# A change to a kernel

A Trainium2 kernel in raw Bass. Each change is traced through the code before it is run; then its result is given, and at the end why.

## The inputs

From the reference program:

~~~python
D_MODEL = 1024
BATCH = 1
SEQ = 1024
DEPTH = 2
DEC_BATCH = 8
DEC_SEQ = 8
PAST_LEN = 4096
PAGE_SIZE = 128
HEAD_DIM = 64
NSA_HEADS = 12
NSA_KV_HEADS = 2
NSA_GROUP = NSA_HEADS // NSA_KV_HEADS
NSA_WIDTH = NSA_HEADS * HEAD_DIM
NSA_KV_WIDTH = NSA_KV_HEADS * HEAD_DIM
CMP_BLOCK = 64
CMP_HIDDEN = 128
SLC_BLOCK = CMP_BLOCK
SLC_TOPN = 16
WINDOW = 512
Q_CHUNK = 64
FORCED_SCORE = 1e4
XATTN_HEADS = 4
XATTN_WIDTH = XATTN_HEADS * HEAD_DIM
N_MEM = 256
POOL_WINDOWS = (2, 4, 8, 16)
POOL_GROUPS = len(POOL_WINDOWS)
POOL_GROUP_DIM = 192
POOL_WIDTH = POOL_GROUPS * POOL_GROUP_DIM
POOL_STATE = max(POOL_WINDOWS) - 1
MIX_WIDTH = NSA_WIDTH + XATTN_WIDTH
NSA_IN_WIDTH = NSA_WIDTH + 6 * NSA_KV_WIDTH + 3 * NSA_HEADS + XATTN_WIDTH
POOL_IN_WIDTH = POOL_WIDTH + XATTN_WIDTH
D_FF = 2816
CONV_WIDTH = 3
REL_BUCKETS = 32
REL_MAX_DIST = 128
N_NSA_LAYERS = (DEPTH + 1) // 2
N_POOL_LAYERS = DEPTH // 2
EPS = 1e-6
NEG_INF = -1e30
kernel_name = 'nsa_pool_hybrid_decode_step'
~~~

The reference program's inputs, by name, type and shape:

~~~text
x_prompt: float32 [1, 1024, 1024]
x_sample: float32 [8, 8, 1024]
cache_nsa_kv: float32 [1, 320, 128, 4, 2, 64]
cache_nsa_win: float32 [1, 8, 512, 2, 2, 64]
cache_mem_kv: float32 [2, 8, 256, 2, 4, 64]
state_pool: float32 [1, 8, 15, 768]
state_ffn_conv: float32 [2, 8, 2, 5632]
page_table: int32 [8, 32]
mem_prompt: float32 [1, 256, 1024]
rel_bias: float32 [32, 12]
g_mix: float32 [2, 1024]
g_mem: float32 [2, 1024]
g_ffn: float32 [2, 1024]
w_in_nsa: float32 [1, 1024, 1828]
q_gain_nsa: float32 [1, 64]
k_gain_nsa: float32 [1, 64]
cmp_pos: float32 [1, 2, 64, 64]
cmp_w1: float32 [1, 2, 64, 64, 128]
cmp_b1: float32 [1, 2, 128]
cmp_w2: float32 [1, 2, 128, 64]
cmp_b2: float32 [1, 2, 64]
w_in_pool: float32 [1, 1024, 1024]
w_pool_grp: float32 [1, 4, 192, 192]
pool_scale: float32 [1, 768]
w_mem_kv: float32 [2, 1024, 512]
xq_gain: float32 [2, 64]
xk_gain: float32 [2, 64]
w_out: float32 [2, 1024, 1024]
w_up: float32 [2, 1024, 5632]
conv_w: float32 [2, 3, 5632]
conv_b: float32 [2, 5632]
w_down: float32 [2, 2816, 1024]
~~~

## The kernel

This version passes the check below. Parts that the changes do not touch are left out, as marked.

~~~python
from contextlib import ExitStack
import math
import numpy as np
import concourse.bass as bass
from concourse import mybir
F32 = mybir.dt.float32
F32R = mybir.dt.float32r
I32 = mybir.dt.int32
ALU = mybir.AluOpType
ACT = mybir.ActivationFunctionType
X = mybir.AxisListType.X
P = 128
D_MODEL = 1024
KC = D_MODEL // P
SEQ = 1024
B, L = 8, 8
# ... lines 17 to 22 left out
PAGES = PAST // PAGE
HD = 64
G, R = 2, 6
# ... lines 26 to 28 left out
CB = 64
L2 = CB // 2
NCP = SEQ // CB
NCS = PAST // CB
# ... lines 33 to 40 left out
POOLW = (2, 4, 8, 16)
# ... lines 42 to 51 left out
CUT = T // CUTS
# ... lines 53 to 56 left out
RING = 4
# ... lines 58 to 63 left out
CHUNK = -(-TH // P)
# ... lines 65 to 98 left out
        self.nc, self.ctx, self.ins, self.outs = nc, ctx, ins, outs
# ... lines 100 to 102 left out
    def sb(self, ctx, name, shape, dtype=F32):
        self.made += 1
        t = ctx.enter_context(self.nc.sbuf_tensor(f"{name}_{self.made}", shape, dtype))
        self.at[t.name] = self.nc.sbuf_base - 4 * math.prod(shape[1:])
        return t
# ... lines 108 to 130 left out
        _, found = k.nc.values_load_multi_w_load_instructions(
            k.cst["page_table"][0:1, bass.ds(b * PAGES + i * LOOKUP, LOOKUP)], engines=(mybir.EngineType.SP,),
            min_val=0, max_val=k.n_pages - 1, skip_runtime_bounds_check_because="VectorE clamped the table to the pages that exist")
# ... lines 134 to 136 left out
    _, found = k.nc.values_load_multi_w_load_instructions(
        k.cst["page_table"][0:1, b * PAGES + a:b * PAGES + e], engines=(kind,), min_val=0, max_val=k.n_pages - 1,
        skip_runtime_bounds_check_because="VectorE clamped the table to the pages that exist")
# ... lines 140 to 147 left out
def with_banks(k, s, *aps):
    split = (CUTS - 1) * CUT
    full = [ap[:, 0:split].rearrange("p (b n) -> p b n", n=CUT) for ap in aps]
    return ((*full, cut_set(k, s)[:, 0:CUTS - 1, :]),
# ... lines 152 to 165 left out
def bias_views(k, area):
# ... lines 167 to 176 left out
    k.vals = take((2, QT, P))
def load_near_bias(k, eng, loaded):
    src = bass.AP(k.row_dram.tensor, P - 1, [[H * RW - 1, P], [RW, H], [1, 256]])
    eng.dma_start(k.near_bias, src).then_inc(loaded, 16)
class Scaled:
    def __init__(self, k, ctx, x, out, gain, room, loaded=None):
# ... lines 183 to 193 left out
    def act(self, act, between=lambda i: None):
        for i in range(KC):
            if self.loaded and i % 2 == 0:
                act.wait_ge(self.loaded[i // 2], 16)
            act.activation(self.out[0][:, i, :], self.x[:, i, :], ACT.Copy, scale=self.gain[:, i:i + 1]).then_inc(self.rounded, 1)
# ... lines 199 to 204 left out
        for done, cols, src, after in ((self.tail_rooted, slice(SEQ, T), self.tail(), self.tail_summed),
                                       (self.rooted, slice(0, SEQ), self.body(), self.summed)):
# ... lines 207 to 246 left out
class Split:
    def __init__(self, k, ctx, src, out, chunks):
        self.src, self.out, self.chunks = src, out, chunks
        self.rounded = k.sem(ctx, "rounded")
        self.split = k.sem(ctx, "split")
    def act(self, act):
        for rows, i in self.chunks:
            act.activation(self.out[0][0:rows, i, :], self.src[0:rows, i, :], ACT.Copy).then_inc(self.rounded, 1)
    def dve(self, dve):
        for n, (rows, i) in enumerate(self.chunks):
# ... lines 257 to 264 left out
    def __init__(self, k, ctx, name, cols, over=None):
# ... lines 266 to 292 left out
        for s, (src, cols) in enumerate(following):
# ... lines 294 to 300 left out
        only = only or range(len(terms))
# ... lines 302 to 321 left out
def project(k, name, w, w_src, n, terms, make_tokens, read, following=(), late_load=None, next_w=None, part_following=True, norm=None):
    cols = len(terms) * P
    with ExitStack() as ctx:
# ... lines 325 to 330 left out
        def _(sp):
            def late(first, end):
                for m in range(first, end):
# ... lines 334 to 420 left out
def first_stage(k, ctx, w, x, x_loaded, parts, z, gain, clamped, rows_loaded):
# ... lines 422 to 488 left out
        src = k.ins["mem"].rearrange("k p t -> p k t")
# ... lines 490 to 581 left out
    def _(act):
# ... lines 583 to 586 left out
        def round_memory(layer, h):
            for i in range(h * HALF, (h + 1) * HALF):
                act.activation(mem_high[layer][:, i, :], mem[:, i, :], ACT.Copy, scale=c["g_mem"][:, layer, i:i + 1]).then_inc(mem_rounded, 1)
        def round_weights(layer, h):
            act.wait_ge(w_loaded[2 * layer + h], 16)
            act.activation(w_high[layer][:, half(h), :], mem_w[:, half(h), :], ACT.Copy).then_inc(w_rounded, 1)
# ... lines 593 to 606 left out
        for dst, src in ((rms[:, :], total), (rms_token[:, :], total_by_token)):
# ... lines 608 to 694 left out
def front(k, z, zs, spare, comp_k, comp_v, w1, gates, rows_loaded):
    nc, c = k.nc, k.cst
    HN = 2 * NORMED
    OWN = NCP // 2
# ... lines 699 to 705 left out
    with ExitStack() as ctx:
# ... lines 707 to 709 left out
        rows = [page_rows(spare),
                k.sb(ctx, "cmp_rows", [P, PAGES + OWN, row_len])[:, :, :]]
# ... lines 712 to 714 left out
        head_rstd = comp_v[:, :, :].rearrange("p b n -> p (b n)")[0:HN, 0:T]
# ... lines 716 to 718 left out
        kc = k.sb(ctx, "cmp_keys", [P, B * NCS + NCP])
        sq, rms = (rows[0][:, 4 * x:4 * x + 4, :].rearrange("p a n -> p (a n)")[:, 0:B * NCS + NCP] for x in range(2))
# ... lines 721 to 755 left out
        key_sums = k.ps[:, 4:6, :].rearrange("p b n -> p (b n)")[:, 0:B * NCS + NCP]
# ... lines 757 to 764 left out
        def key_cols(b):
            return slice(b * NCS, b * NCS + (NCS if b < B else NCP))
# ... lines 767 to 806 left out
        def _(pe):
# ... lines 808 to 838 left out
            def second(b):
# ... lines 840 to 843 left out
                n = NCS if b < B else NCP
# ... lines 845 to 863 left out
                if i >= 2:
                    pe.wait_ge(values_copied, i - 1)
                for t in range(4):
                    at = (4 * (i % 2) + t) * P
                    last = pe.transpose(k.ps[:, 6 + i % 2, t * P:(t + 1) * P], z[:, Z_VS + i // 2, at:at + P], c["ident"][:, :])
                last.then_inc(values_turned, 1)
            pe.wait_ge(w_loaded, 32)
            pe.wait_ge(pos_placed, 1)
            hidden_layer(0)
            pe.wait_ge(gates_on, 1)
            for t in range(QT):
                last = pe.transpose(k.ps[:, 2 + 5 * (t // 4), (t % 4) * P:(t % 4 + 1) * P], z[:, Z_GATE, t * P:(t + 1) * P], c["ident"][:, :])
            last.then_inc(gates_turned, 1)
            pe.wait_ge(spread_rounded, 1)
            for b in range(1, B):
                if b == 1:
                    pe.wait_ge(head_split, 1)
                if b == B - 1:
                    pe.wait_ge(own_written, 2 * G)
                hidden_layer(b, range((b - 1) * 5, b * 5) if b < 3 else ())
                if 3 <= b < 3 + 2 * G:
                    own_move(b - 3)
                if b == 1:
                    pe.wait_ge(gates_copied, 1)
                second(b - 1)
            turn_values(0)
            turn_values(1)
            second(B - 1)
            turn_values(2)
            turn_values(3)
            second(B)
            pe.wait_ge(squared, 1)
            for a, w in ((0, B * NCS), (B * NCS, NCP)):
                last = pe.matmul(key_sums[:, a:a + w], c["halves"][:, :], sq[:, a:a + w], start=True, stop=True)
# ... lines 898 to 903 stand in the diff
            dve.wait_ge(head_rooted, 1)
            dve.reciprocal(head_rstd, head_rstd).then_inc(head_inverted, 1)
            dve.wait_ge(hidden, 1)
            dve.tensor_tensor(bias[:, 0:2], k.ps[:, 0, 0:2 * WIDE].rearrange("p (k n) -> p k n", k=2)[:, :, QP],
                              c["cmp_b1"][:, :], ALU.add).then_inc(bias_ready, 1)
            dve.wait_ge(gates_turned, 1)
            for half in range(2):
                turned_gates = k.ps[:, 2 + 5 * half, :].rearrange("p (t n) -> p t n", t=QB)
                for branch, j in enumerate((1, 2, 0)):
                    last = dve.tensor_copy(gates[:, QB * half:QB * half + QB, :, :, branch].rearrange("p t r g -> p t g r"),
                                           turned_gates[:, :, 32 * j:32 * j + H].rearrange("p t (g r) -> p t g r", g=G))
            last.then_inc(gates_copied, 1)
            dve.wait_ge(head_rounded, 1)
            dve.tensor_tensor(rstd_parts[0:HN, 1, :], head_rstd, rstd_parts[0:HN, 0, :].bitcast(F32), ALU.subtract).then_inc(head_split, 1)
            def scale(u):
                m, a, cols = units[u]
                dve.wait_ge(spread, u + 1)
                dve.scalar_tensor_tensor(out=z[:, m, a:a + cols], in0=z[:, m, a:a + cols], scalar=c["gains"][:, m:m + 1],
                                         in1=k.ps[:, 4 + u % 3, 0:cols], op0=ALU.mult, op1=ALU.mult).then_inc(normed, 1)
            def finish(b):
                n = NCS if b < B else NCP
                dve.wait_ge(mapped, b + 1)
                dve.tensor_scalar(kc[:, key_cols(b)], mapped_keys(b, n), c["cmp_b2k"][:, 0:1], None, ALU.add)
                dve.tensor_tensor(comp_v[0:n, b, :], mapped_values(b, n), c["cmp_b2v"][0:n, :], ALU.add).then_inc(finished, 1)
            for b in range(1, B):
                if b < 3:
                    for u in range((b - 1) * SPREAD_IN, b * SPREAD_IN):
                        scale(u)
                elif b < 3 + 2 * G:
                    kv, g = (b - 3) // G, (b - 3) % G
                    ov = rows[1][:, PAGES:PAGES + OWN, :].rearrange("p a (k l g c) -> p k g l a c", k=2, l=L2, g=G)[:, kv, g, :, :, :]
                    dve.wait_ge(own_moved, b - 2)
                    dve.tensor_copy(ov, k.ps[:, 7, :].rearrange("p (a c l) -> p l a c", l=L2, c=2)).then_inc(own_written, 1)
                finish(b - 1)
            def copy_values(i):
                dve.wait_ge(hidden, B)
                dve.wait_ge(values_turned, i + 1)
                dve.tensor_copy(k.vals[:, i // 2, 4 * (i % 2):4 * (i % 2) + 4, :],
                                k.ps[:, 6 + i % 2, :].rearrange("p (t n) -> p t n", t=4)).then_inc(values_copied, 1)
            copy_values(0)
            copy_values(1)
            finish(B - 1)
            finish(B)
            dve.drain()
            dve.tensor_tensor(sq[:, :], kc[:, :], kc[:, :], ALU.mult).then_inc(squared, 1)
            copy_values(2)
            copy_values(3)
            dve.wait_ge(rooted, 1)
            dve.reciprocal(rms[:, :], rms[:, :])
            dve.drain()
            of_samples, of_prompt = slice(0, B * NCS), key_cols(B)
            dve.wait_ge(samples_kept, 1)
            dve.scalar_tensor_tensor(out=z[:, Z_KS - 1, T - NCP:T], in0=kc[:, of_prompt], scalar=c["gains"][:, Z_KS:Z_KS + 1],
# ... lines 957 to 960 left out
        def _(act):
# ... lines 962 to 972 left out
            act.activation(z[:, Z_GATE, :], z[:, Z_GATE, :], ACT.Sigmoid).then_inc(gates_on, 1)
            act.wait_ge(head_inverted, 1)
            act.wait_ge(parts_cleared, 1)
            act.activation(rstd_parts[0:HN, 0, :], head_rstd, ACT.Copy).then_inc(head_rounded, 1)
            act.wait_ge(bias_ready, 1)
            for b in range(B):
                cols = QP if b < B - 1 else WIDE
                act.wait_ge(hidden, b + 1)
                if b >= 2:
                    act.wait_ge(mapped, b - 1)
                for kv in range(2):
                    last = act.activation(hid[:, b % 2, kv, 0:cols].rearrange("p (g a c) -> p a g c", g=G, c=2),
                                          hidden_bank(b, kv, cols).rearrange("p (a g c) -> p a g c", g=G, c=2), ACT.Gelu_apprx_tanh, bias=bias[:, kv:kv + 1])
                last.then_inc(active, 1)
                if b + 2 < B:
                    load_half(b + 2)
            act.wait_ge(summed, 1)
            act.activation(rms[:, :], key_sums, ACT.Sqrt, bias=c["norm_bias"][:, Z_KS:Z_KS + 1],
                           scale=c["norm_scale"][:, Z_KS:Z_KS + 1]).then_inc(rooted, 1)
def prompt_attention(k, z, gates, area, comp_k, comp_v, mix):
    nc, c = k.nc, k.cst
    WK = WINDOW + P
    CUTW = 3 * P
    NEAR = 2 * P
    SMALL = 4 * P
    RING = 3
    PERIODS = [(i, x) for i in range(R) for x in range(QT // 2)]
    NP = len(PERIODS)
    AHEAD = 3
    SB, TB = 4, 2
    units = [(i, t) for i, x in PERIODS for t in (x, QT - 1 - x)]
    UN = len(units)
    with ExitStack() as ctx:
        sel_small = k.sb(ctx, "logits_selected_small", [P, RING, G, SMALL])
# ... lines 1007 to 1013 stand in the diff
        coef = k.sb(ctx, "coefficients", [P, 2 * RING, G * 3])
        pt = k.sb(ctx, "probs_turned", [P, 4, 512])
        flat_z = z[:, :, :].rearrange("p a n -> p (a n)")
        def thirds(zt):
            third = zt[:, Z_KC:Z_GATE, :].rearrange("p a n -> p (a n)")
            return (third[:, 0:G * SEQ].rearrange("p (g n) -> p g n", g=G),
                    third[:, G * SEQ:G * (SEQ + WK)].rearrange("p (g n) -> p g n", g=G))
# ... lines 1021 to 1027 stand in the diff
        stored = k.sem(ctx, "windows_stored")
        tails_loaded = k.sem(ctx, "bias_tails_loaded")
        scored = k.sem(ctx, "scored")
        taken = k.sem(ctx, "scores_taken")
        biased = k.sem(ctx, "biased")
        exped = k.sem(ctx, "exped")
        ident_rounded = k.sem(ctx, "identity_rounded")
        scaled = k.sem(ctx, "probs_scaled")
        turned = k.sem(ctx, "turned")
        copied = k.sem(ctx, "turned_copied")
        valued = k.sem(ctx, "valued")
        placed = k.sem(ctx, "outputs_placed")
        block = ctx.enter_context(nc.Block())
        def slot(u):
            return u // 2 % RING * 2 + u % 2
        def selected(u):
            s = u // 2 % RING
            if u % 2 == 0:
                return sel_small[:, s, :, :]
            return sel_large[:, s, :, :] if s < RING - 1 else third_sel
        def window(u):
            s = u // 2 % RING
            if u % 2 == 0:
                return win_small[:, s, :, :]
            return win_large[:, s, :, :] if s < RING - 1 else third_win
        def to_turn(u, what):
            s = u // 2 % RING
            if what == "c":
                return turn_lc[:, slot(u), :, :]
            if u % 2 == 0:
                return (turn_sel_small if what == "s" else turn_win_small)[:, s, :, :]
            if s < RING - 1:
                return (turn_sel_large if what == "s" else turn_win_large)[:, s, :, :]
            return turn_third_sel if what == "s" else turn_third_win
# ... lines 1062 to 1064 left out
        def group_list(u):
            t = units[u][1]
            first = 0 if u % 2 == 0 else t - 4
            every = [("s", y * P, y) for y in range(t + 1)]
            every += [("w", (y - first) * P, y) for y in range(first, t + 1)]
            every += [("c", 0, 0)]
            return [(u, every[y:y + 2]) for y in range(0, len(every), 2)]
        groups, ends = [], []
        for u in range(UN):
            groups += group_list(u)
            ends.append(len(groups))
        NGR = len(groups)
        NB = -(-NGR // 2)
        def phase_list(x):
            wl, ws = (QT - x) * P, (x + 1) * P
            first = wl - WK
            recent = ("large", ("keys", Z_KW, first, first + CUTW), [("edge", "w", 0, 0, P, 0), ("far", "w", P, P, CUTW - P, 1)])
            nearest = ("large", ("both", wl - NEAR, wl), [("near", "s", 0, wl - NEAR, NEAR, 2), ("near", "w", NEAR, CUTW, NEAR, 2)])
            oldest = min(CUTW, wl - NEAR) if x == 3 else {0: 2, 1: 1, 2: 2}[x] * P
            old = ("large", ("blocks", oldest), [("blocks", "c", 0, 0, NCP, 0), ("far", "s", NCP, 0, oldest, 0)])
# ... lines 1085 to 1088 left out
            blocks = [("blocks", "c", 0, 0, NCP, 0)]
            if x == 0:
                small = [("small", ("blocks and both", ws), blocks + causal("s", NCP) + causal("w", 2 * NCP + ws))]
            elif x < 3:
                small = [("small", ("blocks", ws), blocks + causal("s", NCP)), ("small", ("keys", Z_KW, 0, ws), causal("w", 0))]
# ... lines 1094 to 1097 left out
        base = [sum(len(lists[q]) for q in range(p)) for p in range(NP + 1)]
# ... lines 1099 to 1111 left out
        def out(u):
            return k.ps[:, 6 + u % 2, 0:P]
        def turned_bank(a):
            return k.ps[:, SB + a % TB, :]
# ... lines 1116 to 1129 left out
        def _(pe):
            def moving(d, what):
                kind, *at = what
                behind_blocks = Z_KS * T - NCP
                if kind == "keys":
                    return z[d, at[0], at[1]:at[2]], at[2] - at[1]
                if kind == "both":
                    return z[d, Z_KS:Z_KS + 2, at[0]:at[1]], 2 * (at[1] - at[0])
                if kind == "blocks":
                    return flat_z[d, behind_blocks:behind_blocks + NCP + at[0]], NCP + at[0]
                return (flat_z[d, behind_blocks:behind_blocks + 2 * T].rearrange("p (s n) -> p s n", s=2)[:, :, 0:NCP + at[0]],
                        2 * (NCP + at[0]))
            def score(p, f):
                i, x = PERIODS[p]
                at = base[p] + f
                if at >= SB // G:
                    pe.wait_ge(taken, G * (at - SB // G + 1))
                query, what, _ = lists[p][f]
                t = x if query == "small" else QT - 1 - x
                for g in range(G):
                    d = group_rows(g)
                    keys, n = moving(d, what)
                    out_at = bank(at, g)[:, 0:n]
                    if "both" in what[0]:
                        out_at = out_at.rearrange("p (s n) -> p s n", s=2)
                    last = pe.matmul(out_at, z[d, i, t * P:(t + 1) * P], keys, start=True, stop=True)
                if f == 0 and x == 3:
                    for g in range(G):
                        d = group_rows(g)
                        last = pe.matmul(bank(at, g)[:, CUTW:CUTW + NCP], z[d, i, x * P:(x + 1) * P], flat_z[d, Z_KS * T - NCP:Z_KS * T], start=True, stop=True)
                last.then_inc(scored, 1)
            def turn(a):
                if a >= NGR:
                    return
                u, group = groups[a]
                if a == 0 or groups[a - 1][0] != u:
                    pe.wait_ge(scaled, u + 1)
# ... lines 1167 to 1176 stand in the diff
                    return
                u, group = groups[a]
                pe.wait_ge(copied, a + 1)
                first = a == 0 or groups[a - 1][0] != u
                if first and u >= 2:
                    pe.wait_ge(placed, u - 1)
# ... lines 1183 to 1190 stand in the diff
            for p, f in [(0, f) for f in range(len(lists[0]))] + [(1, f) for f in range(AHEAD)]:
                score(p, f)
            pe.wait_ge(ident_rounded, 1)
            for j in range(-1, NB):
                if j >= 0:
                    for p, f in places.get(2 * j, ()):
                        score(p, f)
                turn(2 * j + 2)
                turn(2 * j + 3)
                if j >= 0:
                    for p, f in places.get(2 * j + 1, ()):
                        score(p, f)
                    values(2 * j)
                    values(2 * j + 1)
# ... lines 1205 to 1210 stand in the diff
                return k.near_bias[:, h, :]
            def far(h, n):
                return k.near_bias[:, h, 0:1].broadcast_to([P, n])
            def take(dst, src, bias, u, which, x):
                return dve.tensor_tensor_reduce(dst, src, bias, 1.0, LOWEST, ALU.add, ALU.max, mx[:, slot(u), which, x:x + 1])
            def blocks(u, at, g, col):
                i, t = units[u]
                return take(lc[:, slot(u), g, :], bank(at, g)[:, col:col + NCP], k.block_bias[:, i + g * R, 16 - 2 * t:32 - 2 * t], u, g * 3 + 2, 0)
            def lower(u):
                s = slot(u)
                dve.drain()
                dve.tensor_reduce(nmx[:, s, :], mx[:, s, :, :], X, ALU.max)
                dve.drain()
                dve.tensor_scalar(nmx[:, s, :], nmx[:, s, :], -1.0, None, ALU.mult)
                dve.drain()
                dve.tensor_tensor(lc[:, s, :, :], lc[:, s, :, :], nmx[:, s, 2:6:3].rearrange("p (g o) -> p g o", o=1).broadcast_to([P, G, NCP]),
                                  ALU.add).then_inc(biased, 1)
            def phase(p, f):
                at = base[p] + f
                small, large = 2 * p, 2 * p + 1
                i, x = PERIODS[p]
                dve.wait_ge(scored, at + 1)
                if f == 0:
                    if p == 2:
                        dve.wait_ge(rows_stored, 16)
                    if x < 2:
                        dve.memset(mx[:, slot(small), :, 1], LOWEST)
                        dve.drain()
                    elif x == 3:
                        dve.memset(mx[:, slot(large), 0:6:3, 1], LOWEST)
                        dve.drain()
                query, _, takes = lists[p][f]
                u = small if query == "small" else large
                for g in range(G):
                    h = i + g * R
                    b = bank(at, g)
                    for bias, branch, col, dst_at, n, piece in takes:
                        if bias == "blocks":
                            last = blocks(u, at, g, col)
                        else:
                            dst = selected(u) if branch == "s" else window(u)
                            add = {"near": near(h)[:, NEAR - n:NEAR] if n <= NEAR else None, "far": far(h, n), "edge": k.edge_bias[:, h, :]}[bias]
                            last = take(dst[:, g, dst_at:dst_at + n], b[:, col:col + n], add, u, g * 3 + (branch == "w"), piece)
                    if f == 0 and x == 3:
                        last = blocks(small, at, g, CUTW)
# ... lines 1256 to 1260 left out
            def weigh(u):
# ... lines 1262 to 1264 left out
                dve.tensor_reduce(sums[:, s, 2:6:3], lc[:, s, :, :], X, ALU.add)
# ... lines 1266 to 1270 left out
                dve.tensor_tensor(lc[:, s, :, :], lc[:, s, :, :], coef[:, s, 2:6:3].rearrange("p (g o) -> p g o", o=1).broadcast_to([P, G, NCP]), ALU.mult)
                if t == 0:
                    dve.drain()
                    dve.tensor_tensor(lc[:, s, :, :], lc[:, s, :, :],
                                      c["block_mask"][:, 16:32].rearrange("p (g n) -> p g n", g=1).broadcast_to([P, G, NCP]), ALU.mult)
# ... lines 1276 to 1291 left out
                        phase(p + 2, f)
                    if p + 1 < NP and f in (1, 3):
                        weigh(2 * p + 2 + f // 2)
            dve.wait_ge(tails_loaded, 16 * 2 * L)
            tail, far_ = k.row_tail, k.row_far[:, 0:1]
            dve.tensor_copy(k.row_blocks[:, 0:NCS - 2], far_.broadcast_to([ROWS, NCS - 2]))
            dve.tensor_copy(k.row_blocks[:, NCS - 2:NCS - 1], tail[:, 63:64])
            dve.tensor_copy(k.row_blocks[:, NCS - 1:NCS], tail[:, 127:128])
            dve.memset(k.row_select[:, NCS - 2:NBS], 0.0)
            dve.tensor_copy(k.row_select[:, 0:NCS - 2], far_.broadcast_to([ROWS, NCS - 2]))
            dve.tensor_copy(k.row_window[:, 0:WINDOW - P], far_.broadcast_to([ROWS, WINDOW - P]))
            dve.tensor_copy(k.row_window[:, WINDOW - P:WINDOW + L], tail[:, :])
            dve.drain()
            dve.tensor_tensor(k.row_window[:, 0:L], k.row_window[:, 0:L], c["win_mask"][:, :], ALU.add)
        @block.scalar
        def _(act):
            def exponentials(u):
                s = slot(u)
                ws, ww = widths(u)
                def sel(g):
                    v = selected(u)[:, g, 0:ws]
                    act.activation(v, v, ACT.Exp, bias=nmx[:, s, g * 3:g * 3 + 1], accum_out=sums[:, s, g * 3:g * 3 + 1])
                def win(g):
                    v = window(u)[:, g, 0:ww]
                    act.activation(v, v, ACT.Exp, bias=nmx[:, s, g * 3 + 1:g * 3 + 2], accum_out=sums[:, s, g * 3 + 1:g * 3 + 2])
                def step(x):
                    if x == 0:
                        act.wait_ge(biased, u + 1)
                    if x < 4:
                        (sel, win)[x % 2](x // 2)
                    else:
                        act.activation(lc[:, s, :, :], lc[:, s, :, :], ACT.Exp)
                        act.drain().then_inc(exped, 1)
                return step
# ... lines 1326 to 1337 stand in the diff
                act.activation(mix[:, i, t * P:(t + 1) * P], out(u), ACT.Copy).then_inc(placed, 1)
            for u in range(3):
                step = exponentials(u)
                for x in range(STEPS):
                    step(x)
            at = 0
            for p in range(NP):
                count = ends[2 * p + 1] - at
                ahead = [exponentials(u) for u in (2 * p + 3, 2 * p + 4) if u < UN]
                total = STEPS * len(ahead)
                for r in range(count):
                    a = at + r
                    copy(a)
                    if a - 3 in [e - 1 for e in ends]:
                        place(ends.index(a - 2))
                    later = 0 if p else 4
                    first, end = (total * max(0, y - later) // (count - later) for y in (r, r + 1))
                    for x in range(first, end):
                        ahead[x // STEPS](x % STEPS)
                at += count
            for u in range(UN):
                if ends[u] - 1 + 3 >= NGR:
                    place(u)
BUFFERS = 3
FREED = 8
class Past:
    def __init__(self, k, ctx, spare):
        self.kv = [spare.rearrange("p a n -> p (a n)")[:, 0:PAGES * 2 * P].rearrange("p (a n) -> p a n", a=PAGES)]
        self.kv += [k.sb(ctx, f"past_rows{s}", [P, PAGES, 2 * P])[:, :, :] for s in range(1, 2)]
        self.wk = k.sb(ctx, "window_keys", [P, 2, WINDOW])
        self.wv = k.sb(ctx, "window_values", [P, 2, 4, P])
        self.loaded = [k.sem(ctx, f"past_loaded{s}") for s in range(BUFFERS)]
    def load(self, k, sp, b, win_valued=None, pages_read=None):
        s = b % BUFFERS
# ... lines 1372 to 1383 left out
def sample_attention(k, octx, zs, comp_k, comp_v, mix, past, spare, past_spare, first, following):
# ... lines 1385 to 1389 left out
    CHUNK = 512
# ... lines 1391 to 1397 left out
    with ExitStack() as ctx:
# ... lines 1399 to 1410 left out
        lc = in_spare(ROWS, B, NCS)
# ... lines 1412 to 1416 left out
        negt = comp_v[0:ROWS, 0:B, :]
# ... lines 1418 to 1434 left out
        pt = constants_then_probs[:, :].rearrange("p (s x n) -> p s x n", s=3, x=5)
# ... lines 1436 to 1459 left out
        copied = [k.sem(ctx, f"turned_copied{x}") for x in range(2)]
# ... lines 1461 to 1479 left out
        def _(sp):
            for dst, name in ((sum_heads, "sum_heads"), (spread_heads, "spread_heads")):
                sp.dma_start(dst, k.ins[name]).then_inc(c_loaded, 16)
            for b in range(first, B):
# ... lines 1484 to 1488 left out
        def _(pe):
# ... lines 1490 to 1509 left out
            for b in range(B):
                last = pe.matmul(k.ps[:, 2, 0:NCS], sum_heads[:, (B - 1 - b) * GL:(B - 1 - b) * GL + P], lc[:, b, :],
                                 start=b == 0, stop=b == B - 1)
            last.then_inc(imp_summed, 1)
            for b in range(B):
                last = pe.transpose(k.ps[0:NCS, 3 * (b // 4), (b % 4) * ROWS:(b % 4 + 1) * ROWS], lc[:, b, :], ident[0:ROWS, 0:ROWS])
# ... lines 1516 to 1518 left out
            for b in range(B):
                last = pe.matmul(blocks_out(b // 4)[:, b % 4, :], lct[:, b, :], comp_v[0:NCS, b, :], start=True, stop=True)
# ... lines 1521 to 1534 left out
            def turn(b, n):
# ... lines 1536 to 1540 left out
                pe.wait_ge(copied[at % 2], at // 2) if at >= 2 else None
                for x, (what, col, w, _) in enumerate(turn_groups[n]):
                    src = ls[b % 2] if what == "s" else lw[0:ROWS, b % 2, :]
                    last = pe.transpose(k.ps[0:w, 4 + at % 2, x * ROWS:(x + 1) * ROWS], src[:, col:col + w], ident[0:ROWS, 0:ROWS])
                last.then_inc(turned, 1)
            def values(b, n):
# ... lines 1547 to 1550 left out
                pe.wait_ge(copied[at % 2], at // 2 + 1)
                for x, (what, _, w, tile) in enumerate(turn_groups[n]):
                    if what == "w":
                        out, end = outputs(b, 0), 4
                        mv = past.wv[:, b % 2, tile, :] if tile < end else newv[:, b, 1, :]
                    else:
                        out, end = outputs(b, 1), PAGES
                        mv = past.kv[s][:, tile, P:2 * P] if tile < end else newv[:, b, 0, :]
                    last = pe.matmul(out, pt[0:w, at % 3, x, :], mv, start=tile == 0, stop=tile == end)
# ... lines 1560 to 1589 left out
        def copy(eng, b, n):
            at = b * NG + n
            eng.wait_ge(turned, at + 1)
            group = turn_groups[n]
            full = sum(w == P for _, _, w, _ in group)
            for rows, a, e in ((P, 0, full), (L, full, len(group))):
                if a < e:
                    dst = pt[0:rows, at % 3, a:e, :]
                    src = k.ps[0:rows, 4 + at % 2, a * ROWS:e * ROWS].rearrange("p (a n) -> p a n", a=e - a)
                    last = eng.activation(dst, src, ACT.Copy) if eng is nc.scalar else eng.tensor_copy(dst, src)
            last.then_inc(copied[at % 2], 1)
        @block.scalar
        def _(act):
            act.wait_ge(blocks_lowered, 1)
            act.activation(lc[:, :, :], lc[:, :, :], ACT.Exp).then_inc(blocks_exped, 1)
            act.wait_ge(newv_turned, 1)
            for x in range(4):
                last = act.activation(newv[:, 2 * x:2 * x + 2, :, :], k.ps[0:L, 4 + x, :].rearrange("p (b v n) -> p b v n", b=2, v=2), ACT.Copy)
            last.then_inc(newv_copied, 1)
            act.wait_ge(blocks_turned, 1)
            for x in range(2):
                last = act.activation(lct[:, 4 * x:4 * x + 4, :], k.ps[0:NCS, 3 * x, 0:4 * ROWS].rearrange("p (b n) -> p b n", b=4), ACT.Copy)
# ... lines 1612 to 1642 left out
        def _(dve):
# ... lines 1644 to 1655 left out
            dve.tensor_tensor(lc[:, :, :], block_scores(), k.row_blocks[:, :].rearrange("p (o n) -> p o n", o=1).broadcast_to([ROWS, B, NCS]), ALU.add)
            dve.drain()
            dve.tensor_reduce(mm[:, :], lc[:, :, :], X, ALU.max)
            dve.drain()
            dve.tensor_tensor(lc[:, :, :], lc[:, :, :], mm[:, :].rearrange("p (b o) -> p b o", o=1).broadcast_to([ROWS, B, NCS]),
# ... lines 1661 to 1668 left out
            dve.tensor_reduce(bs[:, :], lc[:, :, :], X, ALU.add)
# ... lines 1670 to 1672 left out
            dve.tensor_tensor(lc[:, :, :], lc[:, :, :], bs[:, :].rearrange("p (b o) -> p b o", o=1).broadcast_to([ROWS, B, NCS]),
# ... lines 1674 to 1766 left out
def memory_attention(k, layer, xq, mix_out, past=None, ahead=0, reload=None):
# ... lines 1768 to 1770 left out
    with ExitStack() as ctx:
        keys = k.sb(ctx, "sample_mem_keys", [P, B, 2, NMEM])
        vals = k.sb(ctx, "sample_mem_values", [P, B, 2, 2 * P])
# ... lines 1774 to 1778 left out
        pt = k.sb(ctx, "mem_probs_turned", [P, 4, 512])
        o = k.sb(ctx, "mem_out", [P, 2, 2 * P])
        turn_pr, turn_o = (k.moved_by_bits(name, t) for name, t in (("mem_probs", pr), ("mem_out", o)))
        ident_r = k.sb(ctx, "ident_rounded", [P, P], F32R)
# ... lines 1783 to 1798 left out
        def _(sp):
            sp.dma_start(keys[:], k.ins["cmem_k"][layer].rearrange("b p n -> p b n").rearrange("p b (c n) -> p b c n", c=2)).then_inc(loaded, 16)
            sp.dma_start(vals[:], k.ins["cmem_v"][layer].rearrange("b p n -> p b n").rearrange("p b (c n) -> p b c n", c=2)).then_inc(loaded, 16)
# ... lines 1802 to 1816 left out
        def _(pe):
# ... lines 1818 to 1839 left out
            def turn(n, x):
# ... lines 1841 to 1848 left out
                for y in range(4 if n < QT else 2):
                    last = pe.transpose(k.ps[:, 4 + x, y * P:(y + 1) * P].bitcast(F32R), turn_pr[:, n % 2, (4 * x + y) * P:(4 * x + y + 1) * P], ident_r[:, :])
                last.then_inc(turned, 1)
            def values(n, x):
# ... lines 1853 to 1858 left out
                if n < QT:
                    for hh in range(2):
                        h = head_at(2 * x + hh)
                        for mt in range(2):
                            last = pe.matmul(k.ps[:, VALUES, h * HD:(h + 1) * HD], pt[:, s, (2 * hh + mt) * P:(2 * hh + mt + 1) * P],
                                             k.mem_v[:, layer, mt, h * HD:(h + 1) * HD], start=mt == 0, stop=mt == 1)
                else:
                    for xx in range(NB4):
                        b = (n - QT) * NB4 + xx
                        for mt in range(2):
                            last = pe.matmul(k.ps[32 * xx:32 * xx + 32, VALUES, 0:2 * P], pt[:, s, mt * P + 32 * xx:mt * P + 32 * xx + 32],
                                             vals[:, b, mt, :], start=mt == 0, stop=mt == 1)
                if x + 1 == halves_of(n):
                    last.then_inc(valued, 1)
            def turn_back(n):
# ... lines 1874 to 1876 left out
                for ch in range(2):
                    last = pe.transpose(k.ps[:, BACK, ch * P:(ch + 1) * P].bitcast(F32R), turn_o[:, n % 2, ch * P:(ch + 1) * P], ident_r[:, :])
# ... lines 1879 to 1895 left out
        def _(dve):
# ... lines 1897 to 1906 left out
            def copy_first(n):
# ... lines 1908 to 1915 left out
                dve.tensor_copy(pt[:, 2 * (n % 2), 0:w], k.ps[:, 4, 0:w]).then_inc(first_copied, 1)
# ... lines 1917 to 1926 left out
            dve.tensor_copy(ident_r[:, :], c["ident"][:, :]).then_inc(ident_rounded, 1)
# ... lines 1928 to 1942 left out
        def _(act):
            def place(n):
                act.wait_ge(back, n + 1)
                if n < QT:
                    last = act.activation(mix_out[:, :, n * P:(n + 1) * P], k.ps[:, BACK, 0:2 * P].rearrange("p (c n) -> p c n", c=2), ACT.Copy)
                else:
                    for h in range(XH):
# ... lines 1950 to 1952 left out
                        last = act.activation(samples(mix_out[rows, h // 2, :])[:, b0:b0 + NB4, :], src, ACT.Copy)
# ... lines 1954 to 1966 left out
            def copy_second(n):
# ... lines 1968 to 1972 left out
                act.activation(pt[:, 2 * (n % 2) + 1, :], k.ps[:, 5, :], ACT.Copy).then_inc(second_copied, 1)
# ... lines 1974 to 1982 left out
def pooled_input(k, w, w_src, x, x_saved, mix, xn, following):
# ... lines 1984 to 1986 left out
    groups = len(POOLW)
# ... lines 1988 to 1993 left out
    with ExitStack() as ctx:
# ... lines 1995 to 2042 left out
        def windows(ch):
            return (POOLW[ch],) if ch < groups else POOLW[2 * (ch - groups):2 * (ch - groups) + 2]
# ... lines 2045 to 2087 left out
        def _(pe):
# ... lines 2089 to 2093 left out
            def group(n):
                m = order[n]
                x_ = m // 2 if m < groups else m - groups
                of = [2 * x_, 2 * x_ + 1, groups + x_] if m >= groups else [m, groups + x_]
# ... lines 2098 to 2128 left out
            group(0)
            group(1)
            head_sum(0)
            head_sum(1)
            group(2)
            pe.wait_ge(rooted, 1)
            head_sum(2)
            group(3)
# ... lines 2137 to 2139 left out
            group(4)
# ... lines 2141 to 2144 left out
            group(5)
# ... lines 2146 to 2228 left out
        def _(act):
# ... lines 2230 to 2232 left out
            def round_high(n):
                act.wait_ge(done, n + 1)
                act.activation(parts_of(n)[0], pooled[n], ACT.Copy).then_inc(rounded, 1)
            def out(n):
                m = order[n]
                act.wait_ge(multiplied, n + 1)
                act.activation(in_cuts(mix[:, m, :]), cut_set(k, n % 2), ACT.Copy, scale=c["pool_scale"][:, m:m + 1]).then_inc(scaled, 1)
# ... lines 2240 to 2246 left out
            for n, ch in enumerate(order):
# ... lines 2248 to 2250 left out
                act.activation(es[:, :, 0:PST], state[:, ch, :].rearrange("p (b n) -> p b n", b=B), ACT.Copy).then_inc(state_placed, 1)
                act.wait_ge(placed, n + 1)
                act.wait_ge(state_placed, n + 1)
                act.activation(tails[:, ch, 0:PST], ep[:, SEQ:EP], ACT.Copy)
                act.activation(tails[:, ch, PST:].rearrange("p (b n) -> p b n", b=B), es[:, :, L:ES], ACT.Copy).then_inc(tailed, 1)
# ... lines 2256 to 2274 left out
class FeedForwardSpace:
    def __init__(self, k, ctx, layer, space, x):
# ... lines 2277 to 2298 left out
        self.ring_high = place("weight_blocks_high", [RING, KH * P], F32R, offset=space_at + 2 * 4 * KC * P)
        self.ring_low = place("weight_blocks_low", [RING, KH * P], F32R, offset=space_at + 4 * 4 * KC * P)
# ... lines 2301 to 2313 left out
    def ring(self, n, cols):
        s = (n + (1 if self.layer == 0 else 0)) % RING
# ... lines 2316 to 2318 left out
    def round_first(self, act, w, loaded, blocks):
        for n in blocks:
            act.wait_ge(w.loaded[n % 2], loaded)
            act.activation(self.ring(n, KH * P)[0], self.first_block(w, n), ACT.Copy).then_inc(self.w_rounded, 1)
    def split_first(self, pool, w, loaded, blocks):
        for n in blocks:
# ... lines 2325 to 2342 left out
    def scale(self, act, m):
        return act.activation(self.channel(m), self.tokens(m), ACT.Copy, scale=self.gain[:, m:m + 1])
    def accumulate(self, dve, m):
        dve.drain()
        first = self.channel(0) if m == 1 else self.sum_of_squares
        dve.tensor_tensor(self.sum_of_squares, first, self.channel(m), ALU.add).then_inc(self.accumulated, 1)
    def sum_over_channels(self, pe, src, first):
        for h in range(2):
            for t in range(CHUNK):
                rows = min(P, TH - t * P)
                last = pe.matmul(self.k.ps[0:rows, 7, h * CHUNK + t:h * CHUNK + t + 1], src[:, h, t * P:t * P + rows], self.k.cst["ones"][:, 0:1],
                                 start=first and h == 0 and t == 0, stop=not first, skip_group_check=True)
        return last
def feed_forward(k, layer, f, w, x, space, following=(), next_w=None, result=None, saved=None):
    nc, c = k.nc, k.cst
    PER = KC // 2
    starts = [2 * sum(PAIRS[:p]) for p in range(len(PAIRS))]
# ... lines 2360 to 2363 left out
    with ExitStack() as ctx:
# ... lines 2365 to 2395 left out
        copied = k.sem(ctx, "products_copied")
# ... lines 2397 to 2483 left out
        def wait_read(eng, q, what):
            if q < 0:
                return
            if q == 0:
                eng.wait_ge(copied, ("C11", "C21", "C12", "C22").index(what) + 1)
            elif q >= FC:
                eng.wait_ge(x_added, place_of(q, ("V1", "C11", "V2", "V5", "C22", "C12", "C21").index(what)) - BLOCKS * LAST + 1)
            elif what in ("V1", "V2", "V5", "C21"):
                early = {(LAST, "V1"): -1, (LEAD, "C21"): 1}.get((q, what), 0)
                eng.wait_ge(copied, 4 * q + ("V1", "V2", "V5", "C21").index(what) + 1 + early)
            else:
                eng.wait_ge(added, 3 * (q - 1) + ("C11", "C22", "C12").index(what) + 1)
# ... lines 2496 to 2634 left out
        def _(pe):
# ... lines 2636 to 2682 left out
            def product(q, j):
# ... lines 2684 to 2693 left out
                first = j in (0, 1, 3)
                for kk in range(n):
                    at = slice(kk * P, (kk + 1) * P)
                    for z, (a, b) in enumerate(((wh, high), (wh, low), (wl, high))):
                        for piece in range(2):
                            last = pe.matmul(out[:, piece, :], a[:, at], b[:, kk, piece * HP:(piece + 1) * HP],
                                             start=first and kk == 0 and z == 0, stop=kk == n - 1 and z == 2,
# ... lines 2701 to 2706 left out
        def _(act):
            def round_weights(n):
# ... lines 2709 to 2720 left out
                act.activation(ring(q, j)[0], block_source(q, j), ACT.Copy).then_inc(w_rounded, 1)
            def round_rows(t, rows):
                src, (high, _) = FIRST[t]
                act.activation(high[:, rows, :], src[:, rows, :], ACT.Copy).then_inc(rounded, 1)
            def round_sum(j):
# ... lines 2726 to 2728 left out
                act.activation(up_block(j)[0], UP_RAW[j], ACT.Copy).then_inc(up_rounded, 1)
            def copy_first(what):
                n = ("C11", "C21", "C12", "C22").index(what)
                wait_product(act, 0, 2 + n % 2 + 4 * (n // 2))
                act.activation(in_two(ext[:, n % 2, 2 + n // 2 * TH:2 + n // 2 * TH + TH]), k.ps[:, 2 * n:2 * n + 2, 0:HP], ACT.Copy).then_inc(copied, 1)
            def copy(q, what):
                j, s = {"V1": (0, 0), "V2": (2, 1), "V5": (3, 0)}[what]
                wait_product(act, q, j)
                if (q, what) == (1, "V2"):
                    act.wait_ge(w_summed, sums_by_pool(1) + 4)
                if what == "V5":
                    wait_read(act, q, "C11")
                else:
                    wait_read(act, q - 1, "C22" if what == "V1" else "C12")
                act.activation(in_two(v[:, s, :]), bank(q, "E" if what == "V5" else "A"), ACT.Copy).then_inc(copied, 1)
            def last_quadrant(q):
                wait_product(act, q, BLOCKS - 1)
                act.wait_ge(gated, q)
                act.activation(in_two(ext[:, 1, 2:2 + TH]), bank(q, "A"), ACT.Copy).then_inc(copied, 1)
            def edges(q, av):
# ... lines 2749 to 2751 left out
                act.activation(es[:, :, 0:2], conv_state[:, ch, :].rearrange("p (b n) -> p b n", b=B), ACT.Copy)
                act.activation(es[:, :, 2:2 + L], products, ACT.Copy)
                act.activation(tails[:, ch, 0:2], ext[:, av, SEQ:SEQ + 2], ACT.Copy)
                act.activation(tails[:, ch, 2:].rearrange("p (b n) -> p b n", b=B), products[:, :, L - 2:L], ACT.Copy)
# ... lines 2756 to 2776 left out
            def round_gated(p, j):
# ... lines 2778 to 2782 left out
                act.activation(down_block(p, j)[0], gated_raw(p, j), ACT.Copy).then_inc(d_rounded, 1)
# ... lines 2784 to 2817 left out
            for n in range(2, BLOCKS * (FC - 1)):
# ... lines 2819 to 2827 left out
                round_weights(n + RING)
# ... lines 2829 to 2840 left out
            for p in range(len(PAIRS)):
                for i in range(PER * BLOCKS):
                    round_weights(BLOCKS * (FC - 1 + p * PER) + i + RING)
# ... lines 2844 to 2854 left out
        def _(dve):
# ... lines 2856 to 2861 left out
            full = (CHUNK - 1) * P
            for h in range(2):
                dve.tensor_tensor(spread[:, h, 0:full].rearrange("p (a n) -> p a n", n=P),
                                  c["ident"][:, :].rearrange("p (o n) -> p o n", o=1).broadcast_to([P, CHUNK - 1, P]),
                                  root[:, h, 0:CHUNK - 1].rearrange("p (a o) -> p a o", o=1).broadcast_to([P, CHUNK - 1, P]), ALU.mult)
                dve.tensor_scalar(spread[:, h, full:TH], c["ident"][:, 0:TH - full], root[:, h, CHUNK - 1:CHUNK], None, ALU.mult).then_inc(inverted, 1)
# ... lines 2868 to 2927 left out
            def place(q, what):
                j, copy, s, out = {"C11": (1, "V1", 0, ext[:, 0, 2:2 + TH]), "C22": (4, "V5", 0, ext[:, 1, 2 + TH:2 + TE]),
                                   "C12": (5, "V2", 1, ext[:, 0, 2 + TH:2 + TE])}[what]
                wait_product(dve, q, j)
                wait_read(dve, q, copy)
                dve.tensor_tensor(in_two(out), bank(q, "BAE"[("C11", "C22", "C12").index(what)]), in_two(v[:, s, :]), ALU.add).then_inc(added, 1)
# ... lines 2934 to 3057 left out
def decoder(nc, ins, outs, n_pages):
    with ExitStack() as ctx:
# ... lines 3060 to 3089 left out
        with ExitStack() as l0:
            comp_k = k.sb(l0, "compressed_keys", [P, B + 1, NCS])
            comp_v = k.sb(l0, "compressed_values", [P, B + 1, P])
# ... lines 3093 to 3107 left out
            with ExitStack() as n:
# ... lines 3109 to 3111 left out
                front(k, z, zs, mix, comp_k, comp_v, area, gates, rows_loaded)
                prompt_attention(k, z, gates, area, comp_k, comp_v, mix)
# ... lines 3114 to 3116 left out
            w0 = sample_attention(k, o0, zs, comp_k, comp_v, mix, past, z[:, Z_XQ:, :], past_spare, 2, first_two(ins["w_out0"], KC * P))
# ... lines 3118 to 3141 left out
def pool_channels():
    groups = range(len(POOLW))
    at = np.concatenate([g * PG + np.arange(P) for g in groups] + [g * PG + np.arange(P, PG) for g in groups])
    return at, np.array(POOLW)[at // PG]
def shape_constants():
# ... lines 3147 to 3155 left out
    rows = np.arange(ROWS)
# ... lines 3157 to 3178 left out
    out["head_scale"] = np.stack([np.repeat(scale[:NORMED], 2), np.full(2 * NORMED, scale[0])], 1).astype(f)
    out["head_bias"] = np.stack([np.repeat(bias[:NORMED], 2), np.full(2 * NORMED, bias[0])], 1).astype(f)
# ... lines 3181 to 3190 left out
def lay_out(a):
# ... lines 3192 to 3202 left out
    d["relx"] = np.concatenate([a["rel_bias"], np.full((1, H), NEG, f)], 0)
# ... lines 3204 to 3279 left out
    rows = np.stack([o["rows"][:, at[s], :].T.reshape(T, G, HD) for s in range(6)], 1)
# ... lines 3281 to 3294 left out
~~~

## The check

Each version is built for the chip and then run in the instruction-level simulator with its race detector on. The run must end, and the outputs must be finite and agree with the reference within bounds. A version can fail by a data race, a semaphore race, a deadlock, NaN or inf, wrong values, a read of memory that it has not written, or a refusal by the build. The simulator fills memory that was never written with NaN and refuses most reads of bytes that still belong to an earlier tile. The race detector takes semaphore waits and drains, with what follows from them, as order. Queue order serves between TensorE's matmuls and transposes, except in the row-tile case below; on another engine it does not order a compute instruction's write after an earlier compute instruction's read, whatever the distance. It also counts as data races, when nothing orders them, two engines on one PSUM bank and 32-partition quadrant, reads included; two matmuls from different row tiles of one tiling mode into one bank and quadrant; and two Pool instructions in which different Q7 cores both read or both write the same 16 partitions, the cores being counted from each operand's start partition. A wait on an engine's compute instruction covers its earlier compute instructions. Most reads of SBUF or PSUM bytes last written under another tensor's name are refused, padding included.

## Change 1, to the kernel above

~~~diff
--- before.py
+++ after.py
@@ -898,6 +898,7 @@
             last.then_inc(summed, 1)
         @block.vector
         def _(dve):
+            dve.memset(comp_v[:, B, :], 0.0)
             dve.wait_ge(c_loaded, 16 * len(COMPRESSION))
             dve.tensor_copy(rows[0][:, PAGES, :].rearrange("p (n c) -> p n c", c=2 * G),
                             c["cmp_pos"][:, :, :].rearrange("p k (l o) -> p (k l) o", o=1).broadcast_to([P, 2 * L2, 2 * G])).then_inc(pos_placed, 1)
@@ -1007,7 +1008,8 @@
         win_small = k.sb(ctx, "logits_window_small", [P, RING, G, SMALL])
         sel_large = k.sb(ctx, "logits_selected_large", [P, RING - 1, G, SEQ])
         win_large = k.sb(ctx, "logits_window_large", [P, RING - 1, G, WK])
-        lc = k.sb(ctx, "logits_blocks", [P, 2 * RING, G, NCP])
+        whole_lc = k.sb(ctx, "logits_blocks", [P, 2 * RING, G, P])
+        lc = whole_lc[:, :, :, 0:NCP]
         mx = k.sb(ctx, "maxima", [P, 2 * RING, G * 3, 3])
         nmx = k.sb(ctx, "negated_maxima", [P, 2 * RING, G * 3])
         sums = k.sb(ctx, "sums", [P, 2 * RING, G * 3])
@@ -1021,7 +1023,7 @@
         third_sel, third_win = thirds(z)
         turn_sel_small, turn_win_small, turn_sel_large, turn_win_large, turn_lc = (
             k.moved_by_bits(name, t) for name, t in (("selected_small", sel_small), ("window_small", win_small), ("selected_large", sel_large),
-                                                   ("window_large", win_large), ("blocks", lc)))
+                                                   ("window_large", win_large), ("blocks", whole_lc)))
         turn_third_sel, turn_third_win = thirds(k.moved_by_bits("z", z))
         ident_r = k.sb(ctx, "ident_rounded", [P, P], F32R)
         rows_stored = k.sem(ctx, "rows_stored")
@@ -1167,10 +1169,10 @@
                 if a >= TB:
                     pe.wait_ge(copied, a - TB + 1)
                 for y, (what, col, _) in enumerate(group):
-                    src, w = to_turn(u, what), NCP if what == "c" else P
+                    src = to_turn(u, what)
                     for g in range(G):
                         at_col = (2 * y + g) * P
-                        last = pe.transpose(turned_bank(a)[0:w, at_col:at_col + P].bitcast(F32R), src[:, g, col:col + w], ident_r[:, :])
+                        last = pe.transpose(turned_bank(a)[:, at_col:at_col + P].bitcast(F32R), src[:, g, col:col + P], ident_r[:, :])
                 last.then_inc(turned, 1)
             def values(a):
                 if a >= NGR:
@@ -1183,8 +1185,8 @@
                 for y, (what, _, tile) in enumerate(group):
                     for g in range(G):
                         d = group_rows(g)
-                        w, v = {"s": (P, k.vals[:, 0, tile, d]), "w": (P, k.vals[:, 1, tile, d]), "c": (NCP, comp_v[0:NCP, B, d])}[what]
-                        last = pe.matmul(out(u)[d, :], v, pt[0:w, a % 4, (2 * y + g) * P:(2 * y + g + 1) * P],
+                        v = {"s": k.vals[:, 0, tile, d], "w": k.vals[:, 1, tile, d], "c": comp_v[:, B, d]}[what]
+                        last = pe.matmul(out(u)[d, :], v, pt[:, a % 4, (2 * y + g) * P:(2 * y + g + 1) * P],
                                          start=first and y == 0, stop=what == "c")
                 if group[-1][0] == "c":
                     last.then_inc(valued, 1)
@@ -1205,6 +1207,7 @@
         @block.vector
         def _(dve):
             dve.memset(mx[:], LOWEST)
+            dve.memset(whole_lc[:], 0.0)
             dve.tensor_copy(ident_r[:, :], c["ident"][:, :]).then_inc(ident_rounded, 1)
             dve.drain()
             def near(h):
@@ -1326,12 +1329,8 @@
             STEPS = 5
             def copy(a):
                 act.wait_ge(turned, a + 1)
-                group = groups[a][1]
-                full = sum(what != "c" for what, _, _ in group) * 2 * P
-                for rows, first, end in ((P, 0, full), (NCP, full, len(group) * 2 * P)):
-                    if first < end:
-                        last = act.activation(pt[0:rows, a % 4, first:end], turned_bank(a)[0:rows, first:end], ACT.Copy)
-                last.then_inc(copied, 1)
+                n = len(groups[a][1]) * 2 * P
+                act.activation(pt[:, a % 4, 0:n], turned_bank(a)[:, 0:n], ACT.Copy).then_inc(copied, 1)
             def place(u):
                 i, t = units[u]
                 act.wait_ge(valued, u + 1)
~~~

### Trace

**Step 1. Hunks in order.**
- `front`, vector: a new first instruction `dve.memset(comp_v[:, B, :], 0.0)` on SBUF, 128 partitions, the last 128 columns of `comp_v`. No semaphore.
- `prompt_attention`: `lc` becomes a 16-column view of `whole_lc`, `[P, 6, 2, 128]`.
- `turn_lc` is now built from `whole_lc`.
- `turn`: block transposes take 128 columns and write 128 PSUM rows (banks 4 and 5).
- `values`: block matmuls contract over 128 rows of `comp_v[:, B, d]` and `pt`.
- Vector start: `dve.memset(whole_lc[:], 0.0)`.
- `copy`: one ACT copy per group, still one increment of `copied`.

**Step 2. The widened logits.** Per partition, `lc` was 6·2·16·4 = 768 B and `whole_lc` is 6·2·128·4 = 6144 B, a growth of 5376 B. The total of the live allocations cannot be formed, because `z`, the constants and the areas are declared in omitted lines. The kernel borrows `z` for a third slot, which hints at tight space, but no sum follows from the printed lines.

**Step 3. Who writes the padding, and when?** `dve.memset(whole_lc[:], 0.0)` is followed by the `ident_r` copy with `.then_inc(ident_rounded, 1)`, then `dve.drain()`. Later DVE writes, `take(lc[:, slot(u), g, :], ...)`, come after that drain. PE executes `pe.wait_ge(ident_rounded, 1)` before `turn(0)`, and the wait covers the earlier memset. ACT's `Exp` on `lc` waits for `biased`, which DVE raises after the drain. The bytes carry the name of `whole_lc`, as `lc` is only a view of it. Columns 16 to 127 stay 0: `blocks`, `lower`, the `Exp` and `weigh` all use the 16-column view. This access is ordered on every side.

**Step 4. Transposes and copies.** For a group with a block tile, such as unit 0 with t = 0, the list is s, w, c, giving groups of 2 and 1 entries. Group 1 has n = 1·2·128 = 256: two transposes fill columns 0:128 and 128:256 on 128 partitions, and the copy reads exactly 0:256 of all 128 rows. A full group has n = 512, one whole bank, and `pt[:, a % 4, 0:512]`. Every PSUM byte read was just written. `turned` and `copied` still rise by one per group, so `pe.wait_ge(copied, a + 1)` and `pe.wait_ge(copied, a - TB + 1)` keep their counts. The removed two-part copy had one increment, on its last part, and the single copy replaces it exactly.

**Step 5. The wider contraction.** The matmul takes `comp_v[:, B, d]` with 128 rows against `pt` rows 0:128. Rows 16 to 127 of `pt` are transposed zeros. The product is therefore right if rows 16 to 127 of `comp_v[:, B, :]` are finite. Previously only `comp_v[0:n, B, :]` with n = NCP = 1024/64 = 16 was written by `finish(B)`. The new memset is to supply the rest, so its place in `front` decides.

**Step 6. What else lies in those bytes?** `comp_v` is `[P, B + 1, P]`, 9·128 = 1152 columns flattened. `comp_v[:, B, :]` with B = 8 is flat columns 1024:1152. In `front`:
`head_rstd = comp_v[:, :, :].rearrange("p b n -> p (b n)")[0:HN, 0:T]`.
T = SEQ + B·L = 1024 + 64 = 1088, as the printed slice `slice(SEQ, T)` and the sample sizes agree. So `head_rstd` covers flat columns 0:1088 of partitions 0:HN. Overlap with the memset: columns 1024:1088, partitions 0:HN, which are the sample columns of the head norms. HN is 2·`NORMED`, positive, so the overlap is real.

**Step 7. Is `head_rstd` written by another engine?** DVE does `dve.wait_ge(head_rooted, 1)` and then `dve.reciprocal(head_rstd, head_rstd)`. By its name and by the parallel `act.activation(rms..., ACT.Sqrt...).then_inc(rooted, 1)`, the root is an ACT write raising `head_rooted`. The line lies in omitted lines 962 to 972. It is not among the printed DVE lines, and the reciprocal needs a producer, so the writer is on another engine.

**Step 8. Does anything order the memset before that write?** DVE's increments between the memset and its wait on `head_rooted` are only one: `pos_placed`. Its printed waiter is PE, in `pe.wait_ge(pos_placed, 1)`, directly before `hidden_layer(0)`. ACT's root must precede the `Sigmoid` that raises `gates_on`, since the printed ACT lines after it already wait for `head_inverted`. It depends on head sums, which PE can produce ahead of the `pos_placed` wait; the printed code from that wait to the `gates_on` wait holds only `hidden_layer(0)`. Unless the sums hide inside that call, or an omitted line waits for `pos_placed`, no semaphore leads from the memset to the ACT write. Nor is there an order by queue: the Trainium skill's overview says the engines run in parallel and only semaphores join them. That the memset starts early and takes about a hundred cycles is no order for the detector.

**Step 9. The memset against DVE's own later writes.** The reciprocal comes after the wait on `head_rooted`, which does not imply memset completion without the missing edge. For `finish(B)`, the path is closed: `pos_placed` covers the memset, PE waits for it, and DVE waits for `hidden`. `finish(B)` and PE's later read are therefore ordered after it.

**Step 10. Values left behind.** Had the order held, rows 16:HN of columns 1024:1088 would keep reciprocal roots instead of zeros, if HN exceeds 16. Those are finite and meet `pt` zeros, so the sum is unchanged. No NaN arises from there. The sample code reads only `comp_v[0:NCS, b, :]` for b < 8 and is not affected.

**Step 11. Weighing.** The forecast is a data race: DVE's new memset of `comp_v[:, B, :]` against the write of `head_rstd` in columns 1024:1088, with no printed wait between them. It would be reported whatever the timing. Behind it stand a space refusal, which the 5376 B growth makes possible but which cannot be summed, and a pass, if an omitted wait happens to join the head sums to `pos_placed`.

Verdict before the run: it fails with a data race (chance of passing: 17 in 100).

### Result

The version failed with a data race.

~~~text
RaceCondition: Single-core race (core 0)
WRITE(compressed_values_16) without proper synchronization with prior op WRITE(compressed_values_16) which is DVE instruction #81, but this WRITE is only synchronized with DVE instructions through #80.
Prior Instruction I-2938 : DVE Memset out=[dt.float32@compressed_values_16_set+1024:[[1152, 128], [1, 128]]] mode=Const constant=0 
Current Instruction I-3206 : ACT Activation wait:S[head_summed_107]>=10 out=[dt.float32@compressed_values_16_set:[[1152, 20], [1, 1092]]] in=[dt.float32@banks_set+2048:[[4096, 20], [512, 3], [1, 364]], dt.float32@head_bias_82_set:[[2, 20], [1, 1]], dt.float32@head_scale_81_set:[[2, 20], [1, 1]], 0] func=ActivationFunctionType.Sqrt  update:S[head_rooted_108]++1
~~~

## Trying a fix

Step 8 found it: DVE #81 is the memset from column 1024, and ACT's root is the current write of columns 0:1092 on 20 partitions, synchronized only through #80. A repair must zero `comp_v[:, B, :]` after the last printed read of `head_rstd`, behind a drain.

~~~diff
--- before.py
+++ after.py
@@ -899,5 +899,4 @@
         @block.vector
         def _(dve):
-            dve.memset(comp_v[:, B, :], 0.0)
             dve.wait_ge(c_loaded, 16 * len(COMPRESSION))
             dve.tensor_copy(rows[0][:, PAGES, :].rearrange("p (n c) -> p n c", c=2 * G),
@@ -917,4 +916,6 @@
             dve.wait_ge(head_rounded, 1)
             dve.tensor_tensor(rstd_parts[0:HN, 1, :], head_rstd, rstd_parts[0:HN, 0, :].bitcast(F32), ALU.subtract).then_inc(head_split, 1)
+            dve.drain()
+            dve.memset(comp_v[:, B, :], 0.0)
             def scale(u):
                 m, a, cols = units[u]
~~~

The wait on `head_rounded` puts ACT's root and copy before the memset, and the drain covers DVE's own read. PE's wait for `own_written` covers the memset before `mapped` releases `finish(B)`, so its 16 rows land later. No count or space total changes. An unprinted reader of `head_rstd`, or a fault of the widened logits in `prompt_attention` that the first race hid, remains possible but less likely than a pass. Chance of passing: 85 in 100.

The patched version passed the check.

The pass confirms that `comp_v[:, B, :]` can be zeroed after the head norms and that the check finds no second fault behind the race; it was not run on a chip. It cures the fault and keeps the change, giving up the early clearing. "A repair must zero" there is too strong: a semaphore path from the memset to ACT's root would remove this race too, and the result would stay right if the roots left in rows 16 to 19 are finite, as step 10 takes them to be. That repair was not run. That no left-out line reads `head_rstd` was a guess. The drain was not tested alone.

## Why change 1 failed

The check takes only waits and drains, with what follows from them, as order across engines; the Trainium skill's overview page agrees that engines synchronise only through semaphores. Before the change, DVE's first printed write to `comp_v` was the reciprocal, behind the wait on `head_rooted`, so ACT's root had no earlier printed DVE write to race with.

On a chip (not run) the early memset would probably finish long before the Sqrt, though no semaphore guarantees it. A late one could zero roots before `dve.reciprocal(head_rstd, head_rstd)`. Harm is possible but unproven.

The trace in hindsight. The forecast was right, and by the real cause: steps 6 to 8 found the alias and the missing wait.

Step 6 is false in "T = SEQ + B·L = 1024 + 64 = 1088". The message shows 3·364 = 1092, so the overlap is columns 1024 to 1091, 68 columns rather than 64. Step 10 repeats the error in "columns 1024:1088"; the end is 1092. Neither changes the finding. Step 10 also says too much in "reads only `comp_v[0:NCS, b, :]`": the printed `negt = comp_v[0:ROWS, 0:B, :]` is another view in the sample code, though it too stays below b = 8.

Step 7 guessed ACT as writer from left-out lines, and step 8 guessed the head sums' path; I-3206 and its `head_summed` wait confirm the writer and agree with the path. HN, left open in step 10, is 20, so it does exceed 16.

The space doubt of steps 2 and 11 is settled: the patched version keeps the 5376 B growth and builds.

To carry over. When a clearing write is added to a tensor that also serves as scratch under another view, flatten both views to partition and column ranges and require a semaphore path, in one direction or the other, between the clear and each other engine's access in the overlap, even when the clear is issued first. Against the clearing engine's own earlier reads of those bytes, a wait or a drain is needed as well.
